# A change to a kernel

A Trainium2 kernel in raw Bass. Each change is traced through the code before it is run; then its result is given, and at the end why.

## The inputs

From the reference program:

~~~python
D_MODEL = 1024
BATCH = 1
SEQ = 256
DEPTH = 1
HEAD_DIM = 64
BLOCK_Q = 128
N_SB_HEADS = 4
DIL_PATTERNS = ((128, 1), (512, 4), (2048, 16))
N_DIL_GROUPS = len(DIL_PATTERNS)
N_DIL_HEADS = 4
N_FOX_HEADS = 4
N_DIFF_HEADS = 4
DIFF_QK_DIM = HEAD_DIM // 2
N_BRANCH = 4
BRANCH_WIDTH = 4 * HEAD_DIM
D_FF = 4 * D_MODEL
RMS_EPS = 1e-6
N_ALIBI = N_DIL_GROUPS * N_DIL_HEADS + N_DIFF_HEADS
SB_W = N_SB_HEADS * HEAD_DIM
DIL_W = N_DIL_GROUPS * N_DIL_HEADS * HEAD_DIM
FOX_W = N_FOX_HEADS * HEAD_DIM
DIFF_QK_W = N_DIFF_HEADS * 2 * DIFF_QK_DIM
DIFF_V_W = N_DIFF_HEADS * HEAD_DIM
GATE_W = N_BRANCH * D_MODEL
SPLIT_SIZES = (SB_W,) * 3 + (DIL_W,) * 3 + (FOX_W,) * 3 + (N_FOX_HEADS,) + (DIFF_QK_W, DIFF_QK_W, DIFF_V_W) + (GATE_W,)
D_IN = sum(SPLIT_SIZES)
SPLIT_OFFSETS = tuple(sum(SPLIT_SIZES[:i + 1]) for i in range(len(SPLIT_SIZES) - 1))
DEPTH_2 = 2
N_A_LAYERS = DEPTH_2 // 2
N_B_LAYERS = DEPTH_2 - N_A_LAYERS
RET_HEADS = 4
RET_CHUNK = 128
NSA_HEADS = 16
def setup_inputs(seed=0):
    out = dict(first_inputs(seed))
    for name, value in second_inputs(seed + 1).items():
        if name != "x":
            out[name + "_2"] = value
    return out
def setup_inputs(seed=0):
    import zlib
    import numpy as np
    out = dict(_drawn_inputs(seed))
    spreads = {}
    factors = {'lambda_q2': 3.128, 'lambda_k2': 2.994}
    for name, (base, spread) in spreads.items():
        noise = np.random.default_rng([zlib.crc32(name.encode()), seed]).standard_normal(out[name].shape)
        drawn = base * np.exp(spread * noise) if base else spread * noise
        out[name] = __import__('jax').numpy.asarray(drawn.astype(out[name].dtype))
    for name, factor in factors.items():
        out[name] = (out[name] * factor).astype(out[name].dtype)
    return out
~~~

## The kernel

This version passes the check below. Parts that the changes do not touch are left out, as marked.

~~~python
from contextlib import ExitStack
import numpy as np
import concourse.bass as bass
from concourse import mybir
F32 = mybir.dt.float32
F32R = mybir.dt.float32r
ALU = mybir.AluOpType
ACT = mybir.ActivationFunctionType
AX_X = mybir.AxisListType.X
P = 128
SEQ = 256
D = 1024
KT = D // P
TT = SEQ // P
HD = 64
CW = 256
# ... lines 17 to 19 left out
EPS = 1e-6
MASKED = -1e30
N_CMP, CMP_LEN, CMP_STRIDE, CMP_HIDDEN = 15, 32, 16, 256
GROUPS = 4
RET_HEADS, RET_DV = 4, 512
FFN = 2816
FFN_KT = FFN // P
# ... lines 27 to 31 left out
START = {}
N_CHUNKS = 0
for _name, _n in PHASES:
    START[_name] = N_CHUNKS
# ... lines 36 to 39 left out
GROUP = {}
_g = 0
for _name, _n in PHASES:
    GROUP[_name] = _g
    _g += GROUP_COUNT[_name]
NORMS = ["mix", "mlp", "ret", "ffn0", "nsa", "ffn1"]
class At:
    def __init__(self, const, step=0, it=None):
        self.const, self.step, self.it = const, step, it
    def __add__(self, n):
        return At(self.const + n, self.step, self.it)
    def __sub__(self, n):
        return self + (-n)
    def __mul__(self, n):
        return At(self.const * n, self.step * n, self.it)
    def mod(self, m):
        assert self.step % m == 0
        return self.const % m
    def div(self, m):
        assert self.step % m == 0
        return At(self.const // m, self.step // m, self.it)
    @property
    def value(self):
        return self.const if self.it is None or self.step == 0 else self.it * self.step + self.const
def wait(engine, semaphore, at):
    if isinstance(at, int):
        at = At(at)
    if at.const > 0 or at.step > 0:
        engine.wait_ge(semaphore, at.value)
def build(nc, io):
    with ExitStack() as ctx:
        def sb(name, shape, dt=F32, where=None):
            return (where or ctx).enter_context(nc.sbuf_tensor(name, shape, dt))
        def sem(name):
            return ctx.enter_context(nc.semaphore(name))
# ... lines 75 to 78 left out
        hh = sb("hh", [P, KT, SEQ], F32R)
        hl = sb("hl", [P, KT, SEQ], F32R)
        ident = sb("ident", [P, P])
        gains = sb("gains", [P, len(NORMS) + 1, KT])
        sums = sb("sums", [P, 2 * TT])
# ... lines 84 to 91 stand in the diff
        w2v = sb("w2v", [P, 2, HD])
        b_f = sb("b_f", [4, 1])
        lams = sb("lams", [P, 4, 32])
# ... lines 95 to 104 left out
        xn, = arena(("xn", [P, TT, D], F32))
# ... lines 106 to 118 left out
        hid1h, hid1l, r1, grow1 = arena(("hid1h", [P, 32, SEQ], F32R), ("hid1l", [P, 32, SEQ], F32R),
                                        ("r1", [P, 2, 2, 2, SEQ], F32), ("grow1", [P, D], F32))
        (yth, ytl, rq, rk, ra, cs, decay, rv, rg, ry, rst, mixed0, grow0) = arena(
            ("yth", [P, 16, SEQ], F32R), ("ytl", [P, 16, SEQ], F32R), ("rq", [P, 2, SEQ], F32),
            ("rk", [P, 2, SEQ], F32), ("ra", [P, 2, 2, SEQ], F32), ("cs", [P, 2, SEQ], F32),
            ("decay", [P, RET_HEADS, SEQ], F32), ("rv", [P, TT, RET_DV], F32), ("rg", [P, TT, RET_DV], F32),
            ("ry", [P, TT, RET_DV], F32), ("rst", [P, 384], F32), ("mixed0", [P, TT, D], F32),
            ("grow0", [P, D], F32))
        (hid2h, hid2l, ft, fsil, mixed2, grow2) = arena(
            ("hid2h", [P, FFN_KT, SEQ], F32R), ("hid2l", [P, FFN_KT, SEQ], F32R), ("ft", [P, 2, SEQ], F32),
            ("fsil", [P, 2, SEQ], F32), ("mixed2", [P, TT, D], F32), ("grow2", [P, D], F32))
        (ksw, vsw, nbias, cbias, ys2, relb, hot, stripsb, kct, vct, peb, hidc, pe_in, gate_n, o_n, gate_f) = arena(
            ("ksw", [HD, 2, GROUPS, SEQ], F32), ("vsw", [P, 2, TT, CW], F32), ("nbias", [P, 16, SEQ], F32),
            ("cbias", [P, TT, 16, N_CMP], F32), ("ys2", [P, TT, D], F32), ("relb", [33, 16], F32),
            ("hot", [33, 384], F32), ("stripsb", [16, 384], F32), ("kct", [HD, 60], F32),
            ("vct", [N_CMP, GROUPS, HD], F32), ("peb", [P, 2, 2], F32), ("hidc", [P, 2, 2, 60], F32),
            ("pe_in", [P, 2, 16, 2], F32), ("gate_n", [P, TT, 48], F32), ("o_n", [P, TT, CW], F32),
# ... lines 136 to 139 left out
        kvh, kvl, rgh, rgl = arena_after(after_nsa, ("kvh", [P, KT, SEQ], F32R), ("kvl", [P, KT, SEQ], F32R),
                                         ("rgh", [P, 2, 16, 62], F32R), ("rgl", [P, 2, 16, 62], F32R))
# ... lines 142 to 144 left out
        ysh2, ysl2, mixed1, growb = arena_after(after_nsa, ("ysh2", [P, KT, SEQ], F32R), ("ysl2", [P, KT, SEQ], F32R),
                                                ("mixed1", [P, TT, D], F32), ("growb", [P, D], F32))
        acc = [ctx.enter_context(nc.psum_tensor(f"acc{i}", [P, 512], F32)) for i in range(2)]
        aux = ctx.enter_context(nc.psum_tensor("aux", [P, 6, 512], F32))
        full = [sem(f"full{i}") for i in range(SLOTS)]
        hi_ready, lo_ready = sem("hi_ready"), sem("lo_ready")
# ... lines 151 to 159 stand in the diff
        bias_in = [sem("bias_in0"), sem("bias_in1")]
        v_ready = sem("v_ready")
# ... lines 162 to 167 left out
        ys_ready, ys_turned, ys_hi, ys_lo = sem("ys_ready"), sem("ys_turned"), sem("ys_hi"), sem("ys_lo")
        branch_done = sem("branch_done")
        mix_sum, mix_ready = sem("mix_sum"), sem("mix_ready")
        relu_out, sq_ready, hid_hi, hid_lo = sem("relu_out"), sem("sq_ready"), sem("hid_hi"), sem("hid_lo")
        rot_out = sem("rot_out")
        ret_const = sem("ret_const")
# ... lines 174 to 182 stand in the diff
                                                              sem("strip_io"), sem("nbias_in"))
        wg_ready, cb_out = sem("wg_ready"), sem("cb_out")
# ... lines 185 to 189 left out
        nys_ready, nys_turned, nys_hi, nys_lo = sem("nys_ready"), sem("nys_turned"), sem("nys_hi"), sem("nys_lo")
        y_out = sem("y_out")
        def group_out(engine, g):
            g = g if isinstance(g, At) else At(g)
            wait(engine, acc_out[g.mod(2)], g.div(2) + 1)
# ... lines 195 to 212 left out
        def split_lo(dve, c):
# ... lines 214 to 217 left out
            wait(dve, hi_ready, c + 1)
            nc.vector.tensor_tensor(wl[:, s, :], raw[:, s, :], wh[:, s, :].bitcast(F32),
                                    ALU.subtract).then_inc(lo_ready, 1)
        def take(pe, c):
            wait(pe, lo_ready, c + 1)
        def claim(pe, g):
            wait(pe, acc_out[g.mod(2)], g.div(2))
# ... lines 225 to 243 stand in the diff
                claim(pe, g)
            bank, s = acc[g.mod(2)], c.mod(SLOTS)
            for t in range(TT):
                out = bank[:, t * CW:(t + 1) * CW]
# ... lines 248 to 253 stand in the diff
                    nc.tensor.matmul(out, ah[:, k, tok], wl[:, s, cols], start=False, stop=False,
                                     skip_group_check=True)
                    last = nc.tensor.matmul(out, al[:, k, tok], wh[:, s, cols], start=False,
# ... lines 257 to 285 stand in the diff
                    act.wait_ge(turned, 4 * n + k // 2 + 1)
                nc.scalar.activation(dst[:, k, :], aux[:, k // 2, (k % 2) * SEQ:(k % 2 + 1) * SEQ], ACT.Copy,
                                     scale=gains[:, slot, k:k + 1]).then_inc(norm_hi, 1)
        def norm_dve_lo(dve, count, slot, dst, hi):
            for k in range(KT):
                if k % 2 == 0:
                    dve.wait_ge(norm_hi, KT * count + k + 2)
# ... lines 293 to 305 stand in the diff
                sp.dma_start(raw[:, s, :], io["stream"][s]).then_inc(full[s], 16)
                if s == 0:
                    for dst, src in ((w_f[:], io["w_f"]), (b_f[:], io["b_forget"].rearrange("(n a) -> n a", a=1)),
# ... lines 309 to 311 left out
                        sp.dma_start(dst, src).then_inc(table_in, 16)
# ... lines 313 to 320 left out
            sp.wait_ge(y_out, 16)
        @block.gpsimd
        def _(pool):
            g = nc.gpsimd
            def load(dst, src, s):
                pool.dma_start(dst, src).then_inc(s, 16)
            g.memset(mhalf[:], -0.5).then_inc(setup, 1)
# ... lines 328 to 333 stand in the diff
            for b in range(2, 7):
                pool.wait_ge(scores_out, b - 1)
# ... lines 336 to 342 stand in the diff
                    group_out(pool, GROUP["branch"] + 4 * n + j)
                    if n == 2:
# ... lines 345 to 377 stand in the diff
                    group_out(pool, GROUP["ret"] + 6 * h + i)
                    dst = (rq, rk)[i]
                    if h:
                        pool.wait_ge(st_done, h)
                    g.tensor_tensor(dst[:, 0, :], ra[:, 0, 0, :], ra[:, 1, 1, :], ALU.subtract)
                    g.tensor_tensor(dst[:, 1, :], ra[:, 1, 0, :], ra[:, 0, 1, :], ALU.add).then_inc(rot_out, 1)
# ... lines 384 to 405 stand in the diff
                    for s in range(4):
                        n = At(n0 + s, 4, it)
                        tile = bass.ds((At(s, 4, it)).value, 1)
# ... lines 409 to 420 stand in the diff
            load(relb[32:33, :], io["masked"], nsa_const)
# ... lines 422 to 428 stand in the diff
            g.memset(cbias[:, 0, :, first_late:N_CMP], MASKED)
            load(io["strip"], stripsb[:], strip_io)
# ... lines 431 to 433 left out
            for t, n in ((0, first_late), (1, N_CMP)):
                key = CMP_LEN - 1 + P * (1 - t)
                ins = g.tensor_copy(cbias[:, t, :, 0:n], nbias[:, :, key:key + CMP_STRIDE * (n - 1) + 1:CMP_STRIDE])
# ... lines 437 to 454 stand in the diff
                act.wait_ge(dve_step, 2)
# ... lines 456 to 459 left out
                a.activation(fz[:, 1], fz[:, 1], ACT.Exp, scale=-1.0).then_inc(f_e, 1)
# ... lines 461 to 561 left out
            def norm(n, extra, slot, dst, x_waits):
                norm_act_squares(act, n, x_waits)
                hi_part(n, slot, dst)
            def hi_part(n, slot, dst):
                m = n if n < 3 else n - 1
                for k in range(KT):
                    if k % 2 == 0:
                        act.wait_ge(turned, 4 * m + k // 2 + 1)
                    a.activation(dst[:, k, :], aux[:, k // 2, (k % 2) * SEQ:(k % 2 + 1) * SEQ], ACT.Copy,
# ... lines 571 to 577 stand in the diff
                    c = At(START["up"] + s, 4, it)
                    n = At(s, 4, it)
                    g = At(GROUP["up"] + s, 4, it)
                    split_hi(act, c + 3)
                    wait(act, mm_done, c + 1)
                    a.activation(r1[:, s % 2, 0].rearrange("p a n -> p (a n)"), acc[g.mod(2)][:], ACT.Relu
                                 ).then_inc(acc_out[g.mod(2)], 1)
                    wait(act, sq_ready, n + 1)
                    a.activation(hid1h[:, bass.ds((n * 2).value, 2), :], r1[:, s % 2, 1], ACT.Copy).then_inc(hid_hi, 1)
# ... lines 587 to 593 stand in the diff
                    split_hi(act, c0 + i + 3)
                    g = g0 + i
                    if i in (2, 3):
                        act.wait_ge(mm_done, c0 + i + 1)
                        wait(act, ro_done, 2 * h)
                        a.activation(rv[:, :, (i - 2) * CW:(i - 1) * CW],
                                     acc[g % 2][:].rearrange("p (t n) -> p t n", t=2), ACT.Copy).then_inc(acc_out[g % 2], 1)
# ... lines 601 to 605 left out
                    if i == 4:
                        for t in range(TT):
                            act.wait_ge(ro_done, 2 * h + t + 1)
                            wait(act, ry_turned, 2 * h)
                            a.activation(ry[:, t, :], aux[:, 3 + t, :], ACT.Square,
                                         accum_out=small[:, 4, t:t + 1]).then_inc(ro_sq, 1)
                for kk in range(4):
                    if kk % 2 == 0:
# ... lines 614 to 629 stand in the diff
                def one(c, g, n, s, tile, first):
                    split_hi(act, c + 3)
                    wait(act, mm_done, c + 1)
                    a.activation(fsil[:, s % 2, :], acc[g.mod(2)][:, 0:SEQ], ACT.Silu).then_inc(sil_out, 1)
                    group_out(act, g)
                    a.activation(hid2h[:, tile, :], ft[:, s % 2:s % 2 + 1, :], ACT.Copy).then_inc(hid_hi, 1)
                with act.Fori(0, 5) as it:
                    for s in range(4):
                        one(At(START[name] + s, 4, it), At(GROUP[name] + s, 4, it), At(n0 + s, 4, it), s,
# ... lines 639 to 649 stand in the diff
                    for kk in (k, k + 1):
                        a.activation(dst[:, kk, :], aux[:, kk // 2, (kk % 2) * SEQ:(kk % 2 + 1) * SEQ], ACT.Copy,
                                     scale=gains[:, slot, kk:kk + 1]).then_inc(norm_hi, 1)
# ... lines 653 to 700 left out
            for k in range(KT):
# ... lines 702 to 711 stand in the diff
            steps = [0]
            def chain(ins):
# ... lines 714 to 723 stand in the diff
            chain(v.tensor_reduce(lam[:, 0:2], lamp[:], AX_X, ALU.add))
# ... lines 725 to 891 left out
            def add_to_x(name, per):
                c0, g0 = START[name], GROUP[name]
                for cb in range(4):
# ... lines 895 to 899 left out
                    v.tensor_tensor(xs, xs, acc[g % 2][:].rearrange("p (t n) -> p t n", t=2), ALU.add
                                    ).then_inc(acc_out[g % 2], 1)
            def lo_part(slot, dst, hi, before):
                for k in range(KT):
                    if k % 2 == 0:
                        dve.wait_ge(norm_hi, before + k + 2)
                    v.scalar_tensor_tensor(dst[:, k, :], aux[:, k // 2, (k % 2) * SEQ:(k % 2 + 1) * SEQ],
# ... lines 907 to 913 stand in the diff
                    c = At(START["up"] + s, 4, it)
                    n = At(s, 4, it)
                    g = At(GROUP["up"] + s, 4, it)
                    split_lo(dve, c + 3)
                    wait(dve, acc_out[g.mod(2)], g.div(2) + 1)
                    wait(dve, hid_lo, n + 1)
# ... lines 920 to 936 stand in the diff
                c0, g0 = START["ret"] + 6 * h, GROUP["ret"] + 6 * h
                for i in range(6):
                    split_lo(dve, c0 + i + 3)
                    g = g0 + i
                    if i < 2:
                        dve.wait_ge(mm_done, c0 + i + 1)
# ... lines 943 to 960 left out
                for kk in range(4):
                    if kk % 2 == 0:
# ... lines 963 to 981 stand in the diff
            def ffn_dve(layer):
                name = f"ffn_in_{layer}"
                n0 = 16 + FFN_KT * layer
                s0 = FFN_KT * layer
                def one(c, g, n, m, s):
                    split_lo(dve, c + 3)
                    wait(dve, sil_out, m + 1)
                    wait(dve, hid_lo, n + 1)
                    v.tensor_tensor(ft[:, s % 2, :], fsil[:, s % 2, :], acc[g.mod(2)][:, SEQ:2 * SEQ], ALU.mult
                                    ).then_inc(acc_out[g.mod(2)], 1)
                with dve.Fori(0, 5) as it:
                    for s in range(4):
                        one(At(START[name] + s, 4, it), At(GROUP[name] + s, 4, it), At(n0 + s, 4, it), At(s0 + s, 4, it),
# ... lines 995 to 1006 stand in the diff
                    for kk in (k, k + 1):
                        v.scalar_tensor_tensor(dst[:, kk, :], aux[:, kk // 2, (kk % 2) * SEQ:(kk % 2 + 1) * SEQ],
                                               gains[:, slot, kk:kk + 1], hi[:, kk, :].bitcast(F32),
                                               ALU.mult, ALU.subtract).then_inc(norm_lo, 1)
            kv, g0 = START["kv"], GROUP["kv"]
# ... lines 1012 to 1137 left out
            for k in range(KT):
                if k % 2 == 0:
# ... lines 1140 to 1155 stand in the diff
                    mm(out, h[:, k, :], hh[:, k, :], start=(k == 0))
                    mm(out, h[:, k, :], hl[:, k, :])
# ... lines 1158 to 1190 left out
            def pv(b):
# ... lines 1192 to 1194 left out
                for h in range(4):
# ... lines 1196 to 1199 left out
                    out = aux[:, 5, 256 + h * HD:256 + (h + 1) * HD]
                    mm(out, pt_b1[:, 1, h * P:(h + 1) * P], vh(0), start=True)
# ... lines 1202 to 1208 stand in the diff
                product_t(pe, 3 * p + 1, GROUP["qkv"] + 3 * p + 1, hh, hl)
                if p:
# ... lines 1211 to 1228 left out
            def turn_ys(ys, sem_, ready):
                pe.wait_ge(ready, 1)
                for k in range(KT):
                    for t in range(TT):
                        c0 = (k % 2) * SEQ + t * P
                        tr = nc.tensor.transpose(aux[:, k // 2, c0:c0 + P], ys[:, t, k * P:(k + 1) * P], ident[:])
# ... lines 1235 to 1241 stand in the diff
                s = c.mod(SLOTS)
                for j in range(4):
                    g = At(GROUP["branch"] + 4 * n + j)
                    bank = claim(pe, g)
                    if n == 0:
                        group_out(pe, GROUP["gates"] + 15)
                        group_out(pe, GROUP["gates"] + 14)
# ... lines 1249 to 1286 stand in the diff
                wait(pe, st_out, h)
                for half in range(2):
# ... lines 1289 to 1303 left out
                wait(pe, yt_lo, 4 * h)
                for kk in range(4):
                    for t in range(TT):
                        cc = (kk % 2) * SEQ + t * P
# ... lines 1308 to 1338 stand in the diff
            product_t(pe, kv + 2, g0 + 2, kvh, kvl)
            product_n(pe, kv + 3, g0 + 3, kvh, kvl)
# ... lines 1341 to 1427 left out
            for b in range(12):
                n_turn_of(b)
                if b + 2 < 12:
# ... lines 1431 to 1442 stand in the diff
    n = np.maximum(dist, 0)
    nf = np.maximum(n, 1).astype(np.float32)
# ... lines 1445 to 1477 left out
def k_tiles(w, c0, k0=0, nk=KT, cols=CW):
# ... lines 1479 to 1501 left out
        for c0 in (CW * h, D + CW * h):
# ... lines 1503 to 1513 left out
    kv = a["kv_w_2"]
# ... lines 1515 to 1543 left out
def program(nc, arrays):
    io = {n: nc.dram_tensor(f"in_{n}", v.shape, F32, kind="ExternalInput").ap() for n, v in arrays.items()}
    io["strip"] = nc.dram_tensor("strip", (16, 384), F32, kind="Internal").ap()
# ... lines 1547 to 1558 left out
~~~

## The check

Each version is built for the chip and then run in the instruction-level simulator with its race detector on. The run must end, and the outputs must be finite and agree with the reference within bounds. A version can fail by a data race, a semaphore race, a deadlock, NaN or inf, wrong values, a read of memory that it has not written, or a refusal by the build. The simulator fills memory that was never written with NaN and refuses most reads of bytes that still belong to an earlier tile.

## Change 1, to the kernel above

~~~diff
--- before.py
+++ after.py
@@ -84,8 +84,9 @@
         means = sb("means", [P, TT])
         rstd = sb("rstd", [P, TT])
         mhalf = sb("mhalf", [P, 8])
-        psums = sb("psums", [P, TT, 4])
+        psums = sb("psums", [P, TT, 5])
         psum1 = sb("psum1", [P, TT])
+        scale_d = sb("scale_d", [P, TT, P])
         w_f = sb("w_f", [P, KT, 4])
         wfh, wfl = sb("wfh", [P, KT, 4], F32R), sb("wfl", [P, KT, 4], F32R)
         w2k = sb("w2k", [P, 2, HD])
@@ -151,9 +152,9 @@
         mm_done = sem("mm_done")
         acc_out = [sem("acc_out0"), sem("acc_out1")]
         const_in, table_in = sem("const_in"), sem("table_in")
-        x_in = sem("x_in")
+        x_in = [sem("x_in0"), sem("x_in1")]
         setup = sem("setup")
-        squares, rstd_step, rstd_ready, xn_ready = sem("squares"), sem("rstd_step"), sem("rstd_ready"), sem("xn_ready")
+        squares, rstd_step, rstd_ready, diag_ready = sem("squares"), sem("rstd_step"), sem("rstd_ready"), sem("diag_ready")
         turned, norm_hi, norm_lo = sem("turned"), sem("norm_hi"), sem("norm_lo")
         dve_step = sem("dve_step")
         act_step = sem("act_step")
@@ -174,9 +175,9 @@
         st_done, st_out = sem("st_done"), sem("st_out")
         ro_done, ro_sq, ro_r, ro_y = sem("ro_done"), sem("ro_sq"), sem("ro_r"), sem("ro_y")
         ry_turned, yt_hi, yt_lo = sem("ry_turned"), sem("yt_hi"), sem("yt_lo")
-        post_sq, post_r, post_done = sem("post_sq"), sem("post_r"), sem("post_done")
+        post_mult, post_sq, post_r, post_done = sem("post_mult"), sem("post_sq"), sem("post_r"), sem("post_done")
         first_done = sem("first_done")
-        post_g, post_step = sem("post_g"), sem("post_step")
+        post_step = sem("post_step")
         grow_in = [sem(f"grow_in{i}") for i in range(5)]
         sil_out = sem("sil_out")
         nsa_const, strip_mm, strip_out, strip_io, nbias_in = (sem("nsa_const"), sem("strip_mm"), sem("strip_out"),
@@ -225,19 +226,21 @@
             return acc[g.mod(2)]
         def mm(*args, start=False, stop=False):
             return nc.tensor.matmul(*args, start=start, stop=stop)
-        def product_t(pe, c, g, ah, al):
+        def product_t(pe, c, g, ah, al, ready=None):
             c, g = (c if isinstance(c, At) else At(c)), (g if isinstance(g, At) else At(g))
             take(pe, c)
             bank, s = claim(pe, g), c.mod(SLOTS)
             for sub in range(2):
                 out = bank[:, sub * SEQ:(sub + 1) * SEQ]
                 for k in range(KT):
+                    if ready and sub == 0:
+                        pe.wait_ge(*ready(k))
                     cols = slice(k * CW + sub * P, k * CW + (sub + 1) * P)
                     mm(out, wh[:, s, cols], ah[:, k, :], start=(k == 0))
                     mm(out, wh[:, s, cols], al[:, k, :])
                     last = mm(out, wl[:, s, cols], ah[:, k, :], stop=(k == KT - 1))
             last.then_inc(mm_done, 1)
-        def product_n(pe, c, g, ah, al, k0=0, nk=KT, total=KT):
+        def product_n(pe, c, g, ah, al, k0=0, nk=KT, total=KT, ready=None):
             c, g = (c if isinstance(c, At) else At(c)), (g if isinstance(g, At) else At(g))
             take(pe, c)
             if k0 == 0:
@@ -248,6 +251,8 @@
                 tok = slice(t * P, (t + 1) * P)
                 for kk in range(nk):
                     k = k0 + kk
+                    if ready and t == 0:
+                        pe.wait_ge(*ready(k))
                     cols = slice(kk * CW, (kk + 1) * CW)
                     nc.tensor.matmul(out, ah[:, k, tok], wh[:, s, cols], start=(k == 0 and t == 0), stop=False,
                                      skip_group_check=True)
@@ -257,29 +262,33 @@
                                             stop=(k == total - 1), skip_group_check=True)
             last.then_inc(mm_done, 1)
         def norm_act_squares(act, n, x_waits):
-            for s, v in x_waits:
-                act.wait_ge(s, v)
             for t in range(TT):
+                for s, v in x_waits(t):
+                    act.wait_ge(s, v)
                 nc.scalar.activation(xn[:, t, :], x[:, t, :], ACT.Square,
                                      accum_out=sums[:, t:t + 1]).then_inc(squares, 1)
         def norm_pool(pool, n):
-            pool.wait_ge(squares, TT * (n + 1))
-            nc.gpsimd.tensor_scalar(means[:], sums[:, 0:TT], 1.0 / D, EPS, ALU.mult, ALU.add).then_inc(rstd_step, 1)
-            pool.wait_ge(rstd_step, n + 1)
-            nc.gpsimd.tensor_tensor(rstd[:], means[:], mhalf[:, 0:TT], ALU.pow).then_inc(rstd_ready, 1)
-        def norm_dve_scale(dve, n):
-            dve.wait_ge(rstd_ready, n + 1)
             for t in range(TT):
-                nc.vector.tensor_scalar(xn[:, t, :], x[:, t, :], rstd[:, t:t + 1], None,
-                                        ALU.mult).then_inc(xn_ready, 1)
-        def norm_pe(pe, n):
-            pe.wait_ge(xn_ready, TT * (n + 1))
-            for k in range(KT):
-                for t in range(TT):
+                pool.wait_ge(squares, TT * n + t + 1)
+                nc.gpsimd.tensor_scalar(means[:, t:t + 1], sums[:, t:t + 1], 1.0 / D, EPS, ALU.mult, ALU.add
+                                        ).then_inc(rstd_step, 1)
+                rstd_steps[0] += 1
+                pool.wait_ge(rstd_step, rstd_steps[0])
+                nc.gpsimd.tensor_tensor(rstd[:, t:t + 1], means[:, t:t + 1], mhalf[:, 0:1], ALU.pow
+                                        ).then_inc(rstd_ready, 1)
+        def norm_dve_diagonals(dve, n):
+            for t in range(TT):
+                dve.wait_ge(rstd_ready, TT * n + t + 1)
+                nc.vector.tensor_scalar(scale_d[:, t, :], ident[:], rstd[:, t:t + 1], None,
+                                        ALU.mult).then_inc(diag_ready, 1)
+        def norm_pe(pe, m):
+            for t in range(TT):
+                pe.wait_ge(diag_ready, TT * m + t + 1)
+                for k in range(KT):
                     c0 = (k % 2) * SEQ + t * P
-                    tr = nc.tensor.transpose(aux[:, k // 2, c0:c0 + P], xn[:, t, k * P:(k + 1) * P], ident[:])
-                if k % 2:
-                    tr.then_inc(turned, 1)
+                    tr = mm(aux[:, k // 2, c0:c0 + P], x[:, t, k * P:(k + 1) * P], scale_d[:, t, :], start=True, stop=True)
+                    if t == TT - 1 and k % 2:
+                        tr.then_inc(turned, 1)
         def norm_act_hi(act, n, count, slot, dst):
             for k in range(KT):
                 if k % 2 == 0:
@@ -293,13 +302,15 @@
                 nc.vector.scalar_tensor_tensor(dst[:, k, :], aux[:, k // 2, (k % 2) * SEQ:(k % 2 + 1) * SEQ],
                                                gains[:, slot, k:k + 1], hi[:, k, :].bitcast(F32),
                                                ALU.mult, ALU.subtract).then_inc(norm_lo, 1)
-        def norm_taken(pe, count):
-            pe.wait_ge(norm_lo, KT * (count + 1))
+        def normed(before):
+            return lambda k: (norm_lo, before + k + 1)
+        rstd_steps = [0]
         batches1 = ["sb", "d0", "d1", "d2", "fox", "diff0", "diff1"]
         block = ctx.enter_context(nc.Block())
         @block.sync
         def _(sp):
-            sp.dma_start(x[:], io["x"].rearrange("(t p) d -> p t d", p=P)).then_inc(x_in, 16)
+            for t in range(TT):
+                sp.dma_start(x[:, t, :], io["x"][t * P:(t + 1) * P]).then_inc(x_in[t], 16)
             sp.dma_start(ident[:], io["ident"]).then_inc(const_in, 16)
             sp.dma_start(gains[:], io["gains"]).then_inc(const_in, 16)
             for s in range(SLOTS):
@@ -328,6 +339,7 @@
             g.memset(small[:, 6, 0:1], 0.0).then_inc(hid_lo, 1)
             g.memset(small[:, 6, 1:2], 0.0).then_inc(hid_lo, 1)
             pool.wait_ge(setup, 1)
+            g.memset(psums[:, :, 4:5], EPS).then_inc(setup, 1)
             norm_pool(pool, 0)
             load(bias_b[:, 0], io["bias1"][0], bias_in[0])
             load(bias_b[:, 1], io["bias1"][1], bias_in[1])
@@ -336,7 +348,8 @@
                 load(bias_b[:, b % 2], io["bias1"][b], bias_in[b % 2])
             pool.wait_ge(ro_sq, 1)
             g.tensor_scalar(small[:, 0, :], small[:, 1, :], 1.0 / HD, EPS, ALU.mult, ALU.add).then_inc(rstd_step, 1)
-            pool.wait_ge(rstd_step, 2)
+            rstd_steps[0] += 1
+            pool.wait_ge(rstd_step, rstd_steps[0])
             g.tensor_tensor(small[:, 2, :], small[:, 0, :], mhalf[:], ALU.pow).then_inc(ro_r, 1)
             for n in range(1, 3):
                 for j in range(4):
@@ -345,33 +358,22 @@
                         pool.wait_ge(mix_sum, j + 1)
                     a, b = gate[:, 2 * j:2 * j + 2, :], gate[:, n * KT + 2 * j:n * KT + 2 * j + 2, :]
                     g.tensor_tensor(a, a, b, ALU.add).then_inc(mix_sum, 1)
-            norm_pool_steps = [1]
-            def norm(n):
-                pool.wait_ge(squares, TT * (n + 1))
-                g.tensor_scalar(means[:], sums[:, 0:TT], 1.0 / D, EPS, ALU.mult, ALU.add).then_inc(rstd_step, 1)
-                norm_pool_steps[0] += 1
-                pool.wait_ge(rstd_step, norm_pool_steps[0] + 1)
-                g.tensor_tensor(rstd[:], means[:], mhalf[:, 0:TT], ALU.pow).then_inc(rstd_ready, 1)
             def hid_lo_step(dst_l, full_value, dst_h, n):
                 wait(pool, hid_hi, n + 1)
                 g.tensor_tensor(dst_l, full_value, dst_h.bitcast(F32), ALU.subtract).then_inc(hid_lo, 1)
-            norm(1)
+            norm_pool(pool, 1)
             with pool.Fori(0, 4) as it:
                 for s in range(4):
                     n = At(s, 4, it)
                     tile = bass.ds((n * 2).value, 2)
                     hid_lo_step(hid1l[:, tile, :], r1[:, s % 2, 1], hid1h[:, tile, :], n)
             load(grow1[:], io["grows"][0:1, :].broadcast_to([P, D]), grow_in[0])
-            pool.wait_ge(squares, TT * 3)
-            g.tensor_scalar(means[:], sums[:, 0:TT], 1.0 / D, EPS, ALU.mult, ALU.add).then_inc(rstd_step, 1)
-            norm_pool_steps[0] += 1
-            pool.wait_ge(rstd_step, norm_pool_steps[0] + 1)
-            g.tensor_tensor(rstd[:], means[:], mhalf[:, 0:TT], ALU.pow).then_inc(rstd_ready, 1)
+            norm_pool(pool, 2)
             pool.wait_ge(mm_done, START["ret"])
             load(cs[:], io["cs"], ret_const)
             load(decay[:], io["decay"], ret_const)
             load(grow0[:], io["grows"][1:2, :].broadcast_to([P, D]), grow_in[1])
-            norm(3)
+            norm_pool(pool, 3)
             for h in range(RET_HEADS):
                 for i in range(2):
                     n = 2 * h + i
@@ -384,22 +386,12 @@
                 pool.wait_ge(ro_sq, 1 + 2 * (h + 1))
                 g.tensor_scalar(small[:, 3, 0:2], small[:, 4, 0:2], 1.0 / RET_DV, EPS, ALU.mult, ALU.add
                                 ).then_inc(rstd_step, 1)
-                norm_pool_steps[0] += 1
-                pool.wait_ge(rstd_step, norm_pool_steps[0] + 1)
+                rstd_steps[0] += 1
+                pool.wait_ge(rstd_step, rstd_steps[0])
                 g.tensor_tensor(small[:, 5, 0:2], small[:, 3, 0:2], mhalf[:, 0:2], ALU.pow).then_inc(ro_r, 1)
-            def post(n, mixed, grow):
-                pool.wait_ge(grow_in[n + 1], 16)
-                for cb in range(4):
-                    pool.wait_ge(post_sq, 8 * n + 2 * cb + 2)
-                    cols = slice(cb * CW, (cb + 1) * CW)
-                    for t in range(TT):
-                        ins = g.tensor_tensor(mixed[:, t, cols], mixed[:, t, cols], grow[:, cols], ALU.mult)
-                ins.then_inc(post_g, 1)
+            def post(n):
                 pool.wait_ge(post_step, n + 1)
-                g.tensor_scalar(means[:], psum1[:], 1.0 / D, EPS, ALU.mult, ALU.add).then_inc(rstd_step, 1)
-                norm_pool_steps[0] += 1
-                pool.wait_ge(rstd_step, norm_pool_steps[0] + 1)
-                g.tensor_tensor(rstd[:], means[:], mhalf[:, 0:TT], ALU.pow).then_inc(post_r, 1)
+                g.tensor_tensor(rstd[:], psum1[:], mhalf[:, 0:TT], ALU.pow).then_inc(post_r, 1)
             def ffn_pool(layer):
                 n0 = 16 + FFN_KT * layer
                 with pool.Fori(0, 5) as it:
@@ -409,12 +401,12 @@
                         hid_lo_step(hid2l[:, tile, :], ft[:, s % 2:s % 2 + 1, :], hid2h[:, tile, :], n)
                 for s in range(20, 22):
                     hid_lo_step(hid2l[:, s:s + 1, :], ft[:, s % 2:s % 2 + 1, :], hid2h[:, s:s + 1, :], At(n0 + s))
-            post(0, mixed0, grow0)
+            post(0)
             pool.wait_ge(post_done, TT)
             load(grow2[:], io["grows"][2:3, :].broadcast_to([P, D]), grow_in[2])
-            norm(4)
+            norm_pool(pool, 4)
             ffn_pool(0)
-            post(1, mixed2, grow2)
+            post(1)
             pool.wait_ge(mm_done, START["kv"])
             pool.wait_ge(post_done, 2 * TT)
             load(relb[0:32, :], io["rel_bias"], nsa_const)
@@ -422,7 +414,7 @@
             load(hot[:], io["hot"], nsa_const)
             load(pe_in[:], io["pe_in"], nsa_const)
             load(w_gate[:], io["w_gate"], nsa_const)
-            norm(5)
+            norm_pool(pool, 5)
             pool.wait_ge(strip_out, 1)
             pool.wait_ge(ng_mm, 1)
             first_late = (P - CMP_LEN) // CMP_STRIDE + 1
@@ -437,18 +429,18 @@
             ins.then_inc(cb_out, 1)
             pool.wait_ge(nys_lo, KT)
             load(growb[:], io["grows"][3:4, :].broadcast_to([P, D]), grow_in[3])
-            post(2, mixed1, growb)
+            post(2)
             pool.wait_ge(post_done, 3 * TT)
             load(grow2[:], io["grows"][4:5, :].broadcast_to([P, D]), grow_in[4])
-            norm(6)
+            norm_pool(pool, 6)
             ffn_pool(1)
-            post(3, mixed2, grow2)
+            post(3)
         @block.scalar
         def _(act):
             a = nc.scalar
+            norm_act_squares(act, 0, lambda t: [(x_in[t], 16)])
             for c in range(AHEAD):
                 split_hi(act, c)
-            norm_act_squares(act, 0, [(x_in, 16)])
             act.wait_ge(const_in, 16 * 2)
             norm_act_hi(act, 0, 0, 0, hh)
             def forget_act():
@@ -571,7 +563,7 @@
                                  scale=gains[:, slot, k:k + 1]).then_inc(norm_hi, 1)
             def x_after(name):
                 g = GROUP[name] + GROUP_COUNT[name] - 1
-                return [(acc_out[g % 2], g // 2 + 1), (acc_out[(g - 1) % 2], (g - 1) // 2 + 1)]
+                return lambda t: [(acc_out[g % 2], g // 2 + 1), (acc_out[(g - 1) % 2], (g - 1) // 2 + 1)]
             norm(1, 4, 1, hh, x_after("out"))
             with act.Fori(0, 4) as it:
                 for s in range(4):
@@ -587,7 +579,7 @@
             for i in range(16):
                 split_hi(act, START["down"] + i + 3)
             norm_act_squares(act, 2, x_after("down"))
-            norm(3, 0, 2, hh, [(first_done, TT)])
+            norm(3, 0, 2, hh, lambda t: [(first_done, t + 1)])
             for h in range(RET_HEADS):
                 c0, g0 = START["ret"] + 6 * h, GROUP["ret"] + 6 * h
                 for i in range(6):
@@ -614,16 +606,23 @@
                         act.wait_ge(ry_turned, 2 * h + kk // 2 + 1)
                     a.activation(yth[:, 4 * h + kk, :], aux[:, 1 + kk // 2, (kk % 2) * SEQ:(kk % 2 + 1) * SEQ],
                                  ACT.Copy).then_inc(yt_hi, 1)
-            def post(n, name, per, mixed, junk):
-                c0 = START[name]
+            def post(n, name, per, junk):
+                c0, g0 = START[name], GROUP[name]
                 for cb in range(4):
                     for i in range(per):
                         split_hi(act, c0 + per * cb + i + 3)
-                    group_out(act, GROUP[name] + cb)
-                    wait(act, post_sq, 8 * n + 2 * cb)
+                    act.wait_ge(mm_done, c0 + per * (cb + 1))
+                    g = g0 + cb
                     for t in range(TT):
-                        a.activation(junk[:, t, 0:CW], mixed[:, t, cb * CW:(cb + 1) * CW], ACT.Square,
-                                     accum_out=psums[:, t, cb:cb + 1]).then_inc(post_sq, 1)
+                        if t:
+                            act.wait_ge(post_mult, 4 * n + cb + 1)
+                        if cb and t:
+                            group_out(act, g - 1)
+                        elif cb:
+                            act.wait_ge(post_sq, 4 * n + cb)
+                        a.activation(junk[:, t, 0:CW], acc[g % 2][:, t * CW:(t + 1) * CW], ACT.Square, scale=D ** -0.5,
+                                     accum_out=psums[:, t, cb:cb + 1]
+                                     ).then_inc(acc_out[g % 2] if t else post_sq, 1)
             def ffn_act(layer):
                 name = f"ffn_in_{layer}"
                 n0 = 16 + FFN_KT * layer
@@ -639,11 +638,11 @@
                             bass.ds(At(s, 4, it).value, 1), False)
                 for s in range(20, 22):
                     one(At(START[name] + s), At(GROUP[name] + s), At(n0 + s), s, slice(s, s + 1), False)
-            post(0, "ret_out", 2, mixed0, ry)
-            norm(4, 0, 3, hh, [(post_done, TT)])
+            post(0, "ret_out", 2, ry)
+            norm(4, 0, 3, hh, lambda t: [(post_done, t + 1)])
             ffn_act(0)
-            post(1, "ffn_out_0", 3, mixed2, ft)
-            norm_act_squares(act, 5, [(post_done, 2 * TT)])
+            post(1, "ffn_out_0", 3, ft)
+            norm_act_squares(act, 5, lambda t: [(post_done, TT + t + 1)])
             for k in range(0, KT, 2):
                 act.wait_ge(turned, 4 * 4 + k // 2 + 1)
                 for slot, dst in ((6, kvh), (4, hh)):
@@ -702,10 +701,10 @@
                 if k % 2 == 0:
                     act.wait_ge(nys_turned, k // 2 + 1)
                 a.activation(ysh2[:, k, :].rearrange("p (t n) -> p t n", t=2), turned_back(k), ACT.Copy).then_inc(nys_hi, 1)
-            post(2, "nsa_out", 1, mixed1, o_n)
-            norm(6, 0, 5, hh, [(post_done, 3 * TT)])
+            post(2, "nsa_out", 1, o_n)
+            norm(6, 0, 5, hh, lambda t: [(post_done, 2 * TT + t + 1)])
             ffn_act(1)
-            post(3, "ffn_out_1", 3, mixed2, ft)
+            post(3, "ffn_out_1", 3, ft)
         @block.vector
         def _(dve):
             v = nc.vector
@@ -714,10 +713,10 @@
                 steps[0] += 1
                 ins.then_inc(dve_step, 1)
                 dve.wait_ge(dve_step, steps[0])
+            dve.wait_ge(const_in, 16 * 2)
+            norm_dve_diagonals(dve, 0)
             for c in range(AHEAD):
                 split_lo(dve, c)
-            norm_dve_scale(dve, 0)
-            dve.wait_ge(const_in, 16 * 2)
             norm_dve_lo(dve, 0, 0, hl, hh)
             dve.wait_ge(table_in, 16 * 7)
             chain(v.tensor_tensor(lamp[:], lams[:, 0:4:2, :], lams[:, 1:4:2, :], ALU.mult))
@@ -907,7 +906,7 @@
                                            gains[:, slot, k:k + 1], hi[:, k, :].bitcast(F32),
                                            ALU.mult, ALU.subtract).then_inc(norm_lo, 1)
             add_to_x("out", 1)
-            norm_dve_scale(dve, 1)
+            norm_dve_diagonals(dve, 1)
             lo_part(1, hl, hh, 12)
             with dve.Fori(0, 4) as it:
                 for s in range(4):
@@ -920,17 +919,12 @@
                     rr = r1[:, s % 2, 0]
                     v.tensor_tensor(r1[:, s % 2, 1], rr, rr, ALU.mult).then_inc(sq_ready, 1)
             add_to_x("down", 4)
-            dve.wait_ge(rstd_ready, 3)
+            dve.wait_ge(rstd_ready, 3 * TT)
             dve.wait_ge(grow_in[0], 16)
             for t in range(TT):
                 v.scalar_tensor_tensor(x[:, t, :], x[:, t, :], rstd[:, t:t + 1], grow1[:], ALU.mult,
                                        ALU.mult).then_inc(first_done, 1)
-            xn_scaled = [2]
-            def scale(n_ready):
-                dve.wait_ge(rstd_ready, n_ready)
-                for t in range(TT):
-                    v.tensor_scalar(xn[:, t, :], x[:, t, :], rstd[:, t:t + 1], None, ALU.mult).then_inc(xn_ready, 1)
-            scale(4)
+            norm_dve_diagonals(dve, 3)
             lo_part(2, hl, hh, 20)
             dve.wait_ge(ret_const, 32)
             for h in range(RET_HEADS):
@@ -963,19 +957,22 @@
                         dve.wait_ge(yt_hi, 4 * h + kk + 2)
                     v.tensor_tensor(ytl[:, 4 * h + kk, :], aux[:, 1 + kk // 2, (kk % 2) * SEQ:(kk % 2 + 1) * SEQ],
                                     yth[:, 4 * h + kk, :].bitcast(F32), ALU.subtract).then_inc(yt_lo, 1)
-            def post(n, name, per, mixed):
+            def post(n, name, per, mixed, grow):
                 c0, g0 = START[name], GROUP[name]
+                dve.wait_ge(grow_in[n + 1], 16)
                 for cb in range(4):
                     for i in range(per):
                         split_lo(dve, c0 + per * cb + i + 3)
                     g = g0 + cb
                     dve.wait_ge(mm_done, c0 + per * (cb + 1))
-                    v.tensor_copy(mixed[:, :, cb * CW:(cb + 1) * CW],
-                                  acc[g % 2][:].rearrange("p (t n) -> p t n", t=2)).then_inc(acc_out[g % 2], 1)
-                dve.wait_ge(post_sq, 8 * (n + 1))
+                    cols = slice(cb * CW, (cb + 1) * CW)
+                    v.tensor_tensor(mixed[:, :, cols], acc[g % 2][:].rearrange("p (t n) -> p t n", t=2),
+                                    grow[:, cols].rearrange("p (a n) -> p a n", a=1).broadcast_to([P, TT, CW]), ALU.mult
+                                    ).then_inc(post_mult, 1)
+                group_out(dve, g0 + 3)
                 v.tensor_reduce(psum1[:], psums[:], AX_X, ALU.add).then_inc(post_step, 1)
+                dve.wait_ge(post_mult, 4 * (n + 1))
                 dve.wait_ge(post_r, n + 1)
-                dve.wait_ge(post_g, n + 1)
                 for t in range(TT):
                     v.scalar_tensor_tensor(x[:, t, :], mixed[:, t, :], rstd[:, t:t + 1], x[:, t, :], ALU.mult,
                                            ALU.add).then_inc(post_done, 1)
@@ -995,12 +992,13 @@
                             s)
                 for s in range(20, 22):
                     one(At(START[name] + s), At(GROUP[name] + s), At(n0 + s), At(s0 + s), s)
-            post(0, "ret_out", 2, mixed0)
-            scale(5)
+            dve.wait_ge(setup, 2)
+            post(0, "ret_out", 2, mixed0, grow0)
+            norm_dve_diagonals(dve, 4)
             lo_part(3, hl, hh, 28)
             ffn_dve(0)
-            post(1, "ffn_out_0", 3, mixed2)
-            scale(6)
+            post(1, "ffn_out_0", 3, mixed2, grow2)
+            norm_dve_diagonals(dve, 5)
             for k in range(0, KT, 2):
                 dve.wait_ge(norm_hi, 36 + 2 * k + 4)
                 for slot, dst, hi in ((6, kvl, kvh), (4, hl, hh)):
@@ -1140,16 +1138,17 @@
                     dve.wait_ge(nys_hi, k + 2)
                 v.tensor_tensor(ysl2[:, k, :].rearrange("p (t n) -> p t n", t=2), turned_back(k),
                                 ysh2[:, k, :].bitcast(F32).rearrange("p (t n) -> p t n", t=2), ALU.subtract).then_inc(nys_lo, 1)
-            post(2, "nsa_out", 1, mixed1)
-            scale(7)
+            post(2, "nsa_out", 1, mixed1, growb)
+            norm_dve_diagonals(dve, 6)
             lo_part(5, hl, hh, 52)
             ffn_dve(1)
-            post(3, "ffn_out_1", 3, mixed2)
+            post(3, "ffn_out_1", 3, mixed2, grow2)
         @block.tensor
         def _(pe):
             pe.wait_ge(const_in, 16 * 2)
+            pe.wait_ge(x_in[0], 16)
+            pe.wait_ge(x_in[1], 16)
             norm_pe(pe, 0)
-            norm_taken(pe, 0)
             def few_rows(h, l, n, bank):
                 out = aux[0:n, bank, 0:SEQ]
                 for k in range(KT):
@@ -1202,7 +1201,7 @@
                     last = mm(out, pt_b1[:, 2, h * P:(h + 1) * P], vh(1), stop=True)
                 last.then_inc(pv_done, 1)
             for p in range(6):
-                product_t(pe, 3 * p, GROUP["qkv"] + 3 * p, hh, hl)
+                product_t(pe, 3 * p, GROUP["qkv"] + 3 * p, hh, hl, None if p else normed(0))
                 if p == 0:
                     pe.wait_ge(wf_ready, 2)
                     few_rows(wfh, wfl, 4, 4).then_inc(f_done, 1)
@@ -1235,7 +1234,6 @@
                     if k % 2:
                         tr.then_inc(sem_, 1)
             turn_ys(ys1, ys_turned, ys_ready)
-            pe.wait_ge(ys_lo, KT)
             for n in range(4):
                 c = At(START["branch"] + n)
                 take(pe, c)
@@ -1249,38 +1247,31 @@
                     for sub in range(2):
                         out = bank[:, sub * SEQ:(sub + 1) * SEQ]
                         for k in range(2):
+                            if sub == 0:
+                                pe.wait_ge(ys_lo, 2 * n + k + 1)
                             w = slice(k * D + (2 * j + sub) * P, k * D + (2 * j + sub + 1) * P)
                             mm(out, wh[:, s, w], ysh1[:, 2 * n + k, :], start=(k == 0))
                             mm(out, wh[:, s, w], ysl1[:, 2 * n + k, :])
                             last = mm(out, wl[:, s, w], ysh1[:, 2 * n + k, :], stop=(k == 1))
                     last.then_inc(branch_done if j < 3 else mm_done, 1)
-            pe.wait_ge(norm_lo, KT + 4)
             for i in range(4):
-                product_n(pe, START["out"] + i, GROUP["out"] + i, hh, hl)
-            def turn_norm(n):
-                pe.wait_ge(xn_ready, TT * (n + 1))
-                for k in range(KT):
-                    for t in range(TT):
-                        c0 = (k % 2) * SEQ + t * P
-                        tr = nc.tensor.transpose(aux[:, k // 2, c0:c0 + P], xn[:, t, k * P:(k + 1) * P], ident[:])
-                    if k % 2:
-                        tr.then_inc(turned, 1)
-            turn_norm(1)
-            pe.wait_ge(norm_lo, 12 + KT)
+                product_n(pe, START["out"] + i, GROUP["out"] + i, hh, hl,
+                          ready=None if i else lambda k: (norm_lo, KT + k // 2 + 1))
+            norm_pe(pe, 1)
             with pe.Fori(0, 4) as it:
                 for s in range(4):
-                    product_t(pe, At(START["up"] + s, 4, it), At(GROUP["up"] + s, 4, it), hh, hl)
-            pe.wait_ge(hid_lo, 2 + 16)
+                    product_t(pe, At(START["up"] + s, 4, it), At(GROUP["up"] + s, 4, it), hh, hl,
+                              None if s else normed(12))
             with pe.Fori(0, 2) as it:
                 for cb in range(2):
                     for i in range(4):
                         product_n(pe, At(START["down"] + 4 * cb + i, 8, it), At(GROUP["down"] + cb, 2, it),
-                                  hid1h, hid1l, KT * i, KT, 4 * KT)
-            turn_norm(2)
-            pe.wait_ge(norm_lo, 20 + KT)
+                                  hid1h, hid1l, KT * i, KT, 4 * KT,
+                                  None if cb else lambda k: (hid_lo, 2 + k // 2 + 1))
+            norm_pe(pe, 2)
             for h in range(RET_HEADS):
                 c0, g0 = START["ret"] + 6 * h, GROUP["ret"] + 6 * h
-                product_t(pe, c0, g0, hh, hl)
+                product_t(pe, c0, g0, hh, hl, None if h else normed(20))
                 product_t(pe, c0 + 1, g0 + 1, hh, hl)
                 product_n(pe, c0 + 2, g0 + 2, hh, hl)
                 pe.wait_ge(rot_out, 2 * h + 2)
@@ -1308,31 +1299,30 @@
                         tr = nc.tensor.transpose(aux[:, 1 + kk // 2, cc:cc + P], ry[:, t, kk * P:(kk + 1) * P], ident[:])
                     if kk % 2:
                         tr.then_inc(ry_turned, 1)
-            pe.wait_ge(yt_lo, 16)
             for cb in range(4):
                 for i in range(2):
-                    product_n(pe, START["ret_out"] + 2 * cb + i, GROUP["ret_out"] + cb, yth, ytl, KT * i, KT, 2 * KT)
-            def ffn_pe(layer):
+                    product_n(pe, START["ret_out"] + 2 * cb + i, GROUP["ret_out"] + cb, yth, ytl, KT * i, KT, 2 * KT,
+                              None if cb else lambda k: (yt_lo, k + 1))
+            def ffn_pe(layer, before):
                 i0, g0 = START[f"ffn_in_{layer}"], GROUP[f"ffn_in_{layer}"]
                 with pe.Fori(0, 5) as it:
                     for s in range(4):
-                        product_t(pe, At(i0 + s, 4, it), At(g0 + s, 4, it), hh, hl)
+                        product_t(pe, At(i0 + s, 4, it), At(g0 + s, 4, it), hh, hl, None if s else normed(before))
                 for s in range(20, 22):
                     product_t(pe, i0 + s, g0 + s, hh, hl)
-                pe.wait_ge(hid_lo, 2 + 16 + FFN_KT * (layer + 1))
                 o0, g0 = START[f"ffn_out_{layer}"], GROUP[f"ffn_out_{layer}"]
                 for cb in range(4):
                     for i in range(3):
-                        product_n(pe, o0 + 3 * cb + i, g0 + cb, hid2h, hid2l, KT * i, min(KT, FFN_KT - KT * i), FFN_KT)
-            turn_norm(3)
-            pe.wait_ge(norm_lo, 28 + KT)
-            ffn_pe(0)
-            turn_norm(4)
-            pe.wait_ge(norm_lo, 36 + 2 * KT)
+                        product_n(pe, o0 + 3 * cb + i, g0 + cb, hid2h, hid2l, KT * i, min(KT, FFN_KT - KT * i), FFN_KT,
+                                  None if cb else lambda k: (hid_lo, 2 + 16 + FFN_KT * layer + k + 1))
+            norm_pe(pe, 3)
+            ffn_pe(0, 28)
+            norm_pe(pe, 4)
             kv, g0 = START["kv"], GROUP["kv"]
-            product_t(pe, kv, g0, kvh, kvl)
+            product_t(pe, kv, g0, kvh, kvl, lambda k: (norm_lo, 36 + 4 * (k // 2) + k % 2 + 1))
             pe.wait_ge(nsa_const, 16 * 5)
             pe.wait_ge(wg_ready, 2)
+            pe.wait_ge(norm_lo, 36 + 2 * KT)
             few_rows(wgh, wgl, 48, 0).then_inc(ng_mm, 1)
             mm(aux[0:16, 4, 0:384], relb[:], hot[:], start=True, stop=True).then_inc(strip_mm, 1)
             product_t(pe, kv + 1, g0 + 1, kvh, kvl)
@@ -1431,12 +1421,11 @@
                     n_scores_of(b + 2)
                 n_pv_of(b)
             turn_ys(ys2, nys_turned, nys_ready)
-            pe.wait_ge(nys_lo, KT)
             for i in range(4):
-                product_n(pe, START["nsa_out"] + i, GROUP["nsa_out"] + i, ysh2, ysl2)
-            turn_norm(5)
-            pe.wait_ge(norm_lo, 52 + KT)
-            ffn_pe(1)
+                product_n(pe, START["nsa_out"] + i, GROUP["nsa_out"] + i, ysh2, ysl2,
+                          ready=None if i else lambda k: (nys_lo, k + 1))
+            norm_pe(pe, 5)
+            ffn_pe(1, 52)
 def alibi(n=16):
     return 2.0 ** (-8.0 * np.arange(1, n + 1) / n)
 def t5_bucket(dist):
~~~

### Trace

1. Hunks in order.
   - `psums` grows to [P,TT,5]; `scale_d` [P,TT,P] is new.
   - `x_in` becomes two semaphores; `xn_ready` becomes `diag_ready`; `post_mult` arrives and `post_g` goes.
   - `product_t` and `product_n` gain per-k waits.
   - The norm works per t: squares, rstd, a diagonal `scale_d`, and a matmul of `x` into `aux` banks 0..3.
   - SP loads x in two DMAs. Pool sets `psums[:, :, 4:5]` to EPS, keeps one counter `rstd_steps`, and loses the gain multiply.
   - ACT does its squares before its first splits, and `post` squares straight from `acc`.
   - DVE `post` multiplies `acc` by `grow` into `mixed`.
   - PE waits are spread over k.

2. Norm arithmetic. `mm(aux[...], x[:, t, k*P:(k+1)*P], scale_d[:, t, :])` gives x.T @ diag(rstd), a [128 features, 128 tokens] block, the old scaled transpose. Both operands are declared or used as fp32 in SBUF. Each matmul is its own group with start and stop, so clearing the bank's bits by a neighbour's start loses no partial sum. Columns are (k%2)*256 + t*128, so four blocks fill a bank. `turned` rises only at t=1 with k odd, after both halves of that bank.

3. Norm counts. Diagonals run for n=0,1,3,4,5,6 and `norm_pe` for m=0..5. The wait `TT * m + t + 1` gives 1,2 first, 5,6 for m=2 (n=3), and 11,12 last. `rstd_ready` has two per norm: n=2 is awaited as `3 * TT` = 6, and n=3 as 7,8. `squares` follows the same order. Pool's `rstd_step` is counted at every increment: 2 after norm 0, then 3 at the ro step. All of these agree.

4. Can `scale_d`, `rstd` or `x` be overwritten while still read? DVE writes the next diagonals after `lo_part`, which waited `norm_hi`, hence all four `turned`, hence every PE read. For n=3 at t=0, Pool writes `rstd[:,0:1]` after squares 7, which followed `first_done` 1, the DVE read of that column. PE reads of x[:,0] at n=3 come after diagonal 5, which rests on that same `first_done`. The initial x reads have both `x_in` waits on PE and one per t on ACT. `xn` is now scratch for ACT alone. No overlap appears.

5. Per-k waits. `normed(0)` waits 1..8. The out product waits 8 + k//2 + 1 = 9..12 against the former 12. `up` waits 13..20, ret 21..28, ffn0 29..36. For kv, each pair yields kvl twice and then hl twice, so k=0,1,2,7 wait 37,38,41,50, and the full 52 comes before `few_rows(wgh...)`. ffn1 waits 53..60. `hid_lo` for down goes 3..18; ffn_out of layer 0 goes 19..40 and of layer 1 goes 41..62. `yt_lo` goes 1..16, `ys_lo` and `nys_lo` 1..8. Each last value equals the removed wait, and later trips need no more.

6. Can PE block for ever, having claimed a bank first? For ffn_out chunk 0, PE holds bank g0%2 while awaiting `hid_lo`; the last ffn_in group sits in the other bank, and ACT, DVE and Pool finish it with no later PE work. ACT's splits up to c+3 are the same as before. The first norm needs x, ident, Pool's `setup` and the squares, none of which needs the weight split. No cycle is found.

7. EPS column. Pool waits `setup` 1 and then increments to 2; DVE has `dve.wait_ge(setup, 2)` before the first reduce. The scale D**-0.5 inside Square gives mean parts, four of them plus EPS, so `pow` on `psum1` is the old rstd. The squares never include the gain, before or after, so values agree.

8. DVE `post` operands: one PSUM tensor and one SBUF broadcast, with an SBUF output, so at most one PSUM input as the Trainium skill's PSUM page asks. `grow_in[n + 1]` is awaited, and the load of grow2 waits `post_done`. The final update waits `post_mult` 4(n+1) and `post_r`.

9. ACT `post` order. Take n=0, cb=0, bank b=g0%2. ACT waits `mm_done` c0+2; with t=0, `if t:` is false and `cb` is 0, so it at once reads `acc[g % 2][:, 0:256]`. DVE waits the same `mm_done` c0+2 and reads all of `acc[g % 2]`, 512 columns. Does anything order the two? ACT's wait `post_mult` 1 stands only before t=1. DVE waits on nothing that ACT's t=0 square raises: `post_sq` is awaited only by ACT. So both may read one bank, all four quadrants, at the same time.

10. Does a pair of reads matter? The PSUM page of the Trainium skill says two engines on one bank and quadrant collide, ScalarE read against VectorE read included, with wrong data for the readers. The bytes 0:256 are even common to both. The passing code keeps such pairs apart: `dve.wait_ge(norm_hi, KT * count + k + 2)` at even k holds DVE until ACT has read both halves of the bank, and old `post` squared from SBUF behind `group_out`.

11. Does it recur? At cb=1, ACT's t=0 waits `post_sq` 1, its own earlier square, again not DVE; cb=3 is alike with 3. On n=1..3 the same gap returns with per=3, 1 and 3. Splits before the reads may shift the start times, but with both engines idle on one `mm_done` the overlap is likely.

12. Remaining in `post`: junk at t=0 waits the previous t=0, and at t=1 the previous t=1. `acc_out` rises once per group, after `post_mult` and after both squares in ACT's FIFO order, so PE cannot overwrite early. DVE's reduce waits `group_out(dve, g0 + 3)`, the last square. For n=1 the junk `ft` is free, since chunk 2 waited the last `hid_lo`. These hold.

13. Weighing. Counts, values and lifetimes close. The one open place is ACT's t=0 square against DVE's multiply on one `acc` bank, with only the shared `mm_done` before both. Whether the race detector reports a read against a read cannot be seen in the printed lines, which leaves a real chance of passing. The forecast is a PSUM bank conflict first met in `post(0, "ret_out", ...)`.

Verdict before the run: it fails with a data race (chance of passing: 42 in 100).

### Result

The version failed with a data race.

~~~text
PsumBankConflict: PSUM bank conflict (core 0): Activation READ(acc0) and the earlier DVE READ(acc0) both use PSUM bank 0, partitions 0-31, and nothing orders them: the earlier instruction is DVE instruction #340 and engine Activation is only synchronized with DVE instructions through #337.
Prior Instruction I-2575 : DVE TensorTensor wait:S[mm_done]>=100 out=[dt.float32@mixed0_set:[[2048, 128], [1024, 2], [1, 256]]] in=[dt.float32@acc0_set:[[512, 128], [1, 512]], dt.float32@grow0_set:[[1024, 128], [0, 2], [1, 256]]] op=AluOpType.mult  update:S[post_mult]++1
Current Instruction I-1224 : ACT Activation wait:S[mm_done]>=100 out=[dt.float32@ry_set:[[1024, 128], [1, 256]], dt.float32@psums_set:[[10, 128], [1, 1]]] in=[dt.float32@acc0_set:[[512, 128], [1, 256]], 0, 0.03125, 0] func=ActivationFunctionType.Square  update:S[post_sq]++1
~~~

## Trying a fix

Step 9 found this fault. ACT's `post` square I-1224 and DVE's multiply I-2575 both wait `mm_done` 100 and read `acc0`; ACT is synchronized with DVE only through #337, not #340. `if t:` exempts t=0 from the `post_mult` wait, so it must cover both squares.

~~~diff
--- before.py
+++ after.py
@@ -614,7 +614,6 @@
                     act.wait_ge(mm_done, c0 + per * (cb + 1))
                     g = g0 + cb
+                    act.wait_ge(post_mult, 4 * n + cb + 1)
                     for t in range(TT):
-                        if t:
-                            act.wait_ge(post_mult, 4 * n + cb + 1)
                         if cb and t:
                             group_out(act, g - 1)
~~~

Both squares of every group now follow DVE's multiply on that bank, for all four `post` calls. The reverse order already holds: ACT raises `acc_out` after its t=1 square, and PE claims the bank only then. ACT issues the splits that DVE needs before the new wait, so no cycle closes; counts stay 4n + cb + 1. The main risk is a second fault hidden behind this one, in the regrouped norm or in left-out lines. Chance of passing: 84 in 100.

The patched version passed the check.

The run confirms that the `post_mult` wait ahead of both squares orders ACT after DVE in every `post`; the patched version was not run on a chip. It cures the fault and keeps the direct squares. It gives up only the `t = 0` square's overlap with DVE's multiply. "must cover both squares" is too strong: a DVE wait on the `t = 0` square would also order the pair.

## Why change 1 failed

The rule that decides the case is on the Trainium skill's PSUM page: two engines that access one bank and quadrant at the same time collide, ScalarE read against VectorE read included. Before the change, DVE alone read `acc` in `post`, and ACT squared `mixed` after `group_out`.

A chip would be harmed when the reads overlap: the page measured `PSUM_COLLISION`, status 1004, and wrong data for the readers. This kernel was not run on a chip.

The trace in hindsight. The deciding steps that hold are 9 and 10. The recounts hold: 8 + k//2 + 1 gives 9 to 12, kv gives 37, 38, 41 and 50, ffn_out gives 19 to 40 and 41 to 62. Step 13's doubt, whether a read against a read is reported, is settled: it is. Step 11's recurrence at later blocks and posts follows from the code, but the run stopped at the first pair. Its "likely" overlap in time is a guess that the finding does not need. The patched version passed, so no second fault stood behind this one in the check.

To carry over. When a change lets two engines access the same PSUM bank and quadrant, check that a wait orders every pair of their accesses. Two reads that overlap in time collide too, and a completion wait that both engines share does not order them against each other.
